# A change to a kernel

A Trainium2 kernel in Tile. Each change is traced through the code before it is run; then its result is given, and at the end why.

## The inputs

From the reference program:

~~~python
D_MODEL = 1024
BATCH = 1
SEQ = 512
DEPTH = 2
NUM_META = 16
MIX_WIDTH = D_MODEL
ATTN_HEADS = D_MODEL // 256
QK_NOPE_DIM = 128
QK_ROPE_DIM = 64
V_HEAD_DIM = 128
Q_LORA_RANK = 3 * D_MODEL // 8
KV_LORA_RANK = D_MODEL // 4
ATTN_WIDTH = ATTN_HEADS * V_HEAD_DIM
ATTN_SCALE = 1.0 / math.sqrt(QK_NOPE_DIM + QK_ROPE_DIM)
ROPE_THETA = 10000.0
Q_BLOCK = 128
SSM_WIDTH = MIX_WIDTH - ATTN_WIDTH
SSM_GROUP = 16
SSM_GROUPS = SSM_WIDTH // SSM_GROUP
SSM_STATE = 64
SSM_CHUNK = 128
DT_MIN = 0.001
DT_MAX = 0.1
IN_WIDTH = Q_LORA_RANK + KV_LORA_RANK + QK_ROPE_DIM + SSM_WIDTH
FFN_HIDDEN = -(-8 * D_MODEL // (3 * 256)) * 256
RMS_EPS = 1e-6
kernel_name = "hymba_mla_s5_hybrid_block"
~~~

The reference program's inputs, by name, type and shape:

~~~text
x: float32 [1, 512, 1024]
meta_tokens: float32 [16, 1024]
norm_mix_g: float32 [2, 1024]
w_in: float32 [2, 1024, 1216]
q_norm_g: float32 [2, 384]
w_uq: float32 [2, 384, 768]
kv_norm_g: float32 [2, 256]
w_ukv: float32 [2, 256, 1024]
ssm_a_re: float32 [2, 32, 64]
ssm_a_im: float32 [2, 32, 64]
ssm_log_dt: float32 [2, 32]
ssm_b_re: float32 [2, 32, 64, 16]
ssm_b_im: float32 [2, 32, 64, 16]
ssm_c_re: float32 [2, 32, 16, 64]
ssm_c_im: float32 [2, 32, 16, 64]
ssm_d: float32 [2, 512]
w_glu: float32 [2, 512, 512]
attn_out_g: float32 [2, 512]
ssm_out_g: float32 [2, 512]
w_o: float32 [2, 1024, 1024]
norm_ffn_g: float32 [2, 1024]
w_gate: float32 [2, 1024, 2816]
w_up: float32 [2, 1024, 2816]
w_down: float32 [2, 2816, 1024]
final_norm_g: float32 [1024]
~~~

## The kernel

This version passes the check below. Parts that the changes do not touch are left out, as marked.

~~~python
import math
from contextlib import ExitStack
import numpy as np
import concourse.bass as bass
import concourse.tile as tile
from concourse import mybir
from concourse._compat import with_exitstack
F32 = mybir.dt.float32
F32R = mybir.dt.float32r
BF16 = mybir.dt.bfloat16
I32 = mybir.dt.int32
AF = mybir.ActivationFunctionType
ALU = mybir.AluOpType
AX = mybir.AxisListType
D = 1024
SEQ = 512
DEPTH = 2
NM = 16
L = SEQ + NM
HALF = L // 2
NH = 4
G = 32
HC = 16
CT = 8
NC = L // CT
FFN = 2816
NHT = FFN // 128
EPS = 1e-6
SCALE = 1.0 / math.sqrt(192.0)
FFN_PHASES = (8, 7, 7)
MAGIC = 12582912.0
WC = 1024
SW = 576
TW = 72
GAIN = {}
_c = 0
for _n, _k in (("mix", 8), ("q", 3), ("kv", 2), ("attn", 4), ("ssm", 4), ("ffn", 8), ("d", 4)):
    GAIN[_n] = (_c, _k)
    _c += _k
GAINS_L = _c
GAINS = GAINS_L * DEPTH + 8
@with_exitstack
def trunk(ctx: ExitStack, tc: tile.TileContext, A, out, dbg=None):
    nc = tc.nc
    dbg = dbg or {}
    def pool(name, bufs=1, **kw):
        return ctx.enter_context(tc.tile_pool(name=name, bufs=bufs, **kw))
    cp, wp, pp, gp = pool("cp"), pool("wp", 2), pool("pp", 22), pool("gp", 4)
    sp, qp, tp, np_ = pool("sp", 6), pool("qp", 11), pool("tp", 18), pool("np", 12)
    ps, ps1 = pool("ps", 3, space=bass.MemoryType.PSUM), pool("ps1", 2, space=bass.MemoryType.PSUM)
    dp = pool("dp", space=bass.MemoryType.DRAM)
    V, S, P, T = nc.vector, nc.scalar, nc.gpsimd, nc.tensor
    def pair(name):
        return pp.tile([128, 2, L], F32R, tag="pair", name=name)
    def single(name, w=L, p=sp):
        t = p.tile([128, SW], F32, tag="single", name=name)
        return t[:, :w]
    def side(name, w=L):
        return single(name, w, qp)
    def wide(name):
        return sp.tile([128, 1360], F32, tag="wide", name=name, bufs=2)
    def acc2(name="acc"):
        return ps.tile([128, 2, 512], F32, tag="acc", name=name)
    def halves(ap):
        return ap.rearrange("p (a b) -> p a b", a=2)
    def pv(p):
        return p[:, :, 0:HALF]
    def dump(name, ap):
        if name in dbg:
            nc.sync.dma_start(dbg[name], ap)
    def tt(e, o, a, b, op):
        e.tensor_tensor(out=o, in0=a, in1=b, op=op)
    def mul(e, o, a, b):
        tt(e, o, a, b, ALU.mult)
    h = []
    for k in range(8):
        t = cp.tile([128, L], F32, name=f"h{k}")
        nc.sync.dma_start(t, A["hT"][:, k, :])
        h.append(t)
    cst = cp.tile([128, 386], F32, name="cst")
    nc.scalar.dma_start(cst, A["cst"])
    gains = cp.tile([128, GAINS], F32, name="gains")
    nc.scalar.dma_start(gains, A["gains"])
    ident, ones = cst[:, 0:128], cst[:, 128:256]
    sneg, spos = cst[:, 384:385], cst[:, 385:386]
    identb = cp.tile([128, 128], BF16, name="identb")
    maskb = cp.tile([128, 128], BF16, name="maskb")
    S.copy(identb, ident)
    S.copy(maskb, cst[:, 256:384])
    def gain(l, n, k):
        c, _ = GAIN[n]
        c += l * GAINS_L + k
        return gains[:, c:c + 1]
    def wload(src, lo_on=V):
        n = src.shape[-1]
        raw = wp.tile([128, WC], F32, tag="raw", name="raw", bufs=3)
        nc.sync.dma_start(raw[:, :n], src)
        hi = wp.tile([128, WC], F32R, tag="whi", name="whi")
        lo = wp.tile([128, WC], F32R, tag="wlo", name="wlo")
        S.copy(hi[:, :n], raw[:, :n])
        tt(lo_on, lo[:, :n], raw[:, :n], hi[:, :n].bitcast(F32), ALU.subtract)
        return hi, lo
    def product(acc, w, off, xs):
        hi, lo = w
        n = len(xs)
        for k, x in enumerate(xs):
            c = slice(off + k * 128, off + (k + 1) * 128)
            for j, (wt, xi) in enumerate(((hi, 0), (hi, 1), (lo, 0))):
                for a in range(2):
                    T.matmul(acc[:, a, 0:HALF], wt[:, c], x[:, xi, a * HALF:(a + 1) * HALF],
                             start=k == 0 and j == 0, stop=k == n - 1 and j == 2)
    def linear(xs, src, evac, lo_on=V, ms=None):
        K = len(xs)
        per = src.shape[-1] // (K * 128)
        for c in range(src.shape[0]):
            if ms is not None and c not in ms:
                continue
            w = wload(src[c], lo_on)
            for i in range(per):
                acc = acc2()
                product(acc, w, i * K * 128, xs)
                evac(c * per + i, acc)
                yield
    def run(g):
        for _ in g:
            pass
    def split(dst, src, scale=None):
        hi, lo = dst
        if scale is None:
            S.copy(hi, src)
            tt(V, lo, src, hi.bitcast(F32), ALU.subtract)
        else:
            S.activation(hi, src, AF.Copy, scale=scale)
            V.scalar_tensor_tensor(out=lo, in0=src, scalar=scale, in1=hi.bitcast(F32), op0=ALU.mult, op1=ALU.subtract)
    class Squares:
        def __init__(self, name, get=single, on=V):
            self.acc, self.name, self.get, self.on = None, name, get, on
        def add(self, src):
            if self.acc is None:
                self.acc = self.get(self.name)
                S.activation(self.acc, src, AF.Square)
            else:
                t = self.get(self.name + "t")
                S.activation(t, src, AF.Square)
                tt(self.on, self.acc, self.acc, t, ALU.add)
    def rsqrt(y, t, m):
        V.tensor_single_scalar(out=t.bitcast(I32), in_=m.bitcast(I32), scalar=1, op=ALU.logical_shift_right)
        V.tensor_scalar(out=y.bitcast(I32), in0=t.bitcast(I32), scalar1=-1, scalar2=0x5F3759DF, op0=ALU.mult, op1=ALU.add)
        for _ in range(3):
            mul(V, t, y, y)
            V.scalar_tensor_tensor(out=t, in0=t, scalar=-0.5, in1=m, op0=ALU.mult, op1=ALU.mult)
            V.scalar_tensor_tensor(out=y, in0=t, scalar=1.5, in1=y, op0=ALU.add, op1=ALU.mult)
    norms = [0]
    def rnorm(sq, n, eps=EPS, get=single, cols=None):
        acc = acc2("nacc")
        for a in range(2):
            T.matmul(acc[0:1, a, 0:HALF], ones[:, 0:1], sq[:, a * HALF:(a + 1) * HALF], start=True, stop=True)
        row = single("row")[0:1]
        S.activation(halves(row), acc[0:1, :, 0:HALF], AF.Copy, scale=1.0 / n, bias=eps)
        w = np_.tile([NC, 3 * CT], F32, tag="nw", name="nw", bufs=2)
        m, y, t = (w[:, i * CT:(i + 1) * CT] for i in range(3))
        nc.sync.dma_start(m, row)
        rsqrt(y, t, m)
        d = dp.tile([1, L], F32, name=f"norm{norms[0]}")
        norms[0] += 1
        nc.sync.dma_start(d, y)
        r = get("nr")
        nc.sync.dma_start(r, d.to_broadcast([128, L]))
        if cols is not None:
            nc.sync.dma_start(cols[0:16, 0:1], d[:, 0:16].rearrange("a p -> p a"))
            nc.sync.dma_start(cols[:, 1:5], d[:, 16:L].rearrange("a (i p) -> p (a i)", p=128))
        return r
    NL = G
    prm, mats = {}, {}
    def small(name):
        return tp.tile([128, NL], F32, tag="small", name=name)
    def prep_small(l):
        E = V
# ... lines 179 to 182 left out
        def rnd(o, x, c):
            E.tensor_scalar(out=o, in0=x, scalar1=c, scalar2=MAGIC, op0=ALU.mult, op1=ALU.add)
            E.tensor_scalar(out=o, in0=o, scalar1=-MAGIC, scalar2=None, op0=ALU.add)
        def stt(o, a, s, b, op0, op1):
            E.scalar_tensor_tensor(out=o, in0=a, scalar=s, in1=b, op0=op0, op1=op1)
        def exp(o, x):
# ... lines 189 to 197 left out
            e = tp.tile([128, NL], I32, tag="int", name="e", bufs=2)
# ... lines 199 to 202 left out
        dt, mag, x, th = small("dt"), small("mag"), small("x"), small("th")
# ... lines 204 to 224 left out
        m, am, b = small("m"), small("am"), small("b")
# ... lines 226 to 245 left out
        tq = tp.tile([128, 4 * NL], F32, tag="tq", name="tq", bufs=2)
        tq = tq.rearrange("p (t g) -> p t g", t=4)
        def cmul(re, im, d, n, a0, br, bi):
            br, bi = (x.unsqueeze(1).to_broadcast([128, n, NL]) for x in (br, bi))
            t1 = tq[:, 0:n]
            dr, di, ar, ai = re[:, d:d + n], im[:, d:d + n], re[:, a0:a0 + n], im[:, a0:a0 + n]
            mul(E, dr, ar, br)
            mul(E, t1, ai, bi)
            tt(E, dr, dr, t1, ALU.subtract)
            mul(E, di, ar, bi)
            mul(E, t1, ai, br)
            tt(E, di, di, t1, ALU.add)
# ... lines 258 to 262 left out
        CR, CI = small("CR"), small("CI")
# ... lines 264 to 268 left out
        V.reciprocal(out=den, in_=den)
# ... lines 270 to 277 left out
        cc = tp.tile([128, 4 * NL], F32, tag="cc", name="cc", bufs=1)
# ... lines 279 to 287 left out
        S.activation(pr, pr, AF.Copy, scale=spos)
        S.activation(pi, pi, AF.Copy, scale=-1.0)
        yield
        mag8 = cp.tile([128, NL], F32, tag="mag8", name="mag8", bufs=DEPTH)
# ... lines 292 to 294 left out
        def square(dr, di, ar, ai):
            q = small("q")
            mul(E, q, ai, ai)
            mul(E, dr, ar, ar)
            tt(E, dr, dr, q, ALU.subtract)
            stt(di, ar, 2.0, ai, ALU.mult, ALU.mult)
        def power2(a, n):
            for i in range(n):
                b2 = small("e0"), small("e1")
                square(*b2, *a)
                a = b2
            return a
# ... lines 307 to 325 left out
        prm.update(prr=prr, pir=pir, CR=CRk, CIn=CIn, CIp=CIp, prs=pr, pim=pi, lo=lo, hi=hi)
    def prep_tables(l, q, ea, eb):
        gs = slice(q * 8, q * 8 + 8)
        def big(ap, ax, n):
            return ap[:, :, gs].rearrange("p t g -> p g t").unsqueeze(ax).to_broadcast([128, 8, 9, 8])
        hi = [big(x, 3, 9) for x in prm["hi"]]
        lo = [big(x, 2, 8) for x in prm["lo"]]
        v = lambda ap: ap.rearrange("p (g a b) -> p g a b", g=8, b=8)
        dst = dp.tile([128, 2 * 8 * TW], F32, name=f"tab{l}_{q}")
        for x, E in ((0, ea), (1, eb)):
            t, c = side("tab", 8 * TW), side("tabt", 8 * TW)
            mul(E, v(t), hi[0], lo[x])
            mul(E, v(c), hi[1], lo[1 - x])
            tt(E, t, t, c, ALU.add if x else ALU.subtract)
            nc.sync.dma_start(dst[:, x * 8 * TW:(x + 1) * 8 * TW], t)
            yield
        mats["tab", l, q] = dst
    def prep_mats(l, u, ea, eb):
        g0 = u * 4
        gs = slice(g0, g0 + 4)
        raw = side("bc", 512)
        nc.scalar.dma_start(raw[:, 0:256], A["ssmbc"][l, u])
        b1, b2, c1, c2 = (raw[:, i * 64:(i + 1) * 64].rearrange("p (g h) -> p g h", g=4) for i in range(4))
        def bh(ap):
            return ap[:, gs].unsqueeze(2).to_broadcast([128, 4, HC])
        bb1, bb2, t = (raw[:, i * 64:(i + 1) * 64].rearrange("p (g h) -> p g h", g=4) for i in (4, 5, 6))
        for o, x, y, ci in ((bb1, b1, b2, "CIn"), (bb2, b2, b1, "CIp")):
            mul(ea, o, x, bh(prm["CR"]))
            mul(ea, t, y, bh(prm[ci]))
            tt(ea, o, o, t, ALU.add)
        yield
        def power(E, dst, tmp, x1, x2, p1, p2, n):
            def bt(ap):
                return ap.unsqueeze(2).to_broadcast([128, 4, n, HC])
            def bp(ap):
                return ap[:, :, gs].rearrange("p t g -> p g t").unsqueeze(3).to_broadcast([128, 4, n, HC])
            mul(E, dst, bt(x1), bp(p1))
            mul(E, tmp, bt(x2), bp(p2))
            tt(E, dst, dst, tmp, ALU.add)
        v4 = lambda ap: ap.rearrange("p (g t h) -> p g t h", g=4, h=HC)
        X, tmp = side("X", 512), side("Xt", 512)
        power(ea, v4(X), v4(tmp), bb1, bb2, prm["prr"], prm["pir"], 8)
        pt = ps1.tile([128, 512], F32, tag="one", name="pt")
        for g in range(4):
            T.transpose(pt[:, g * 128:(g + 1) * 128], X[:, g * 128:(g + 1) * 128], ident)
        XT = side("XT", 512)
        S.copy(XT, pt)
        dst = dp.tile([128, 512], F32, name=f"xt{l}_{u}")
        nc.sync.dma_start(dst, XT)
        mats["xt", l, u] = dst
        yield
        C, tmp = side("C", 576), side("Ct", 576)
        power(eb, v4(C), v4(tmp), c1, c2, prm["prs"], prm["pim"], 9)
        dst = dp.tile([128, 4, 128], F32, name=f"c8{l}_{u}")
        nc.sync.dma_start(dst, C.rearrange("p (g w) -> p g w", g=4)[:, :, 16:144])
        mats["c8", l, u] = dst
        pk = ps1.tile([128, 512], F32, tag="one", name="pk")
        for g in range(4):
            T.matmul(pk[0:16, g * 128:(g + 1) * 128], bb1[:, g, :], C[:, g * 144:g * 144 + 128], start=True, stop=True)
        K = side("K", 512)
        S.copy(K[0:16], pk[0:16])
        dst = dp.tile([16, 512], F32, name=f"k{l}_{u}")
        nc.sync.dma_start(dst, K[0:16])
        mats["k", l, u] = dst
        yield
    def prep(l, ea, eb):
        yield from prep_small(l)
        for q in range(4):
            yield from prep_quarter(l, q, ea, eb)
    def prep_quarter(l, q, ea, eb):
        yield from prep_tables(l, q, ea, eb)
        for u in range(2):
            yield from prep_mats(l, q * 2 + u, ea, eb)
    def norm_in(l, n):
        xs = []
        for k in range(8):
            x = pair("x")
            split((x[:, 0], x[:, 1]), h[k], gain(l, n, k))
            xs.append(x)
        sq = Squares("sq", on=P)
        for k in range(8):
            sq.add(h[k])
        return xs, rnorm(sq.acc, D)
    def ssm_states(l, q, ud):
        U = side("U")
        nc.sync.dma_start(U.rearrange("p (g c) -> p g c", c=NC), ud[q].rearrange("j (h g) c -> (j h) g c", h=HC))
        va = acc2("va")
        for hf in range(2):
            xt = side("xt", 512)
            nc.sync.dma_start(xt, mats["xt", l, q * 2 + hf])
            for i in range(4):
                g = hf * 4 + i
                T.matmul(va[:, hf, i * NC:(i + 1) * NC], xt[:, i * 128:(i + 1) * 128], U[:, g * NC:(g + 1) * NC], start=True, stop=True)
        yield
        ct, st = side("ct", 8 * TW), side("st", 8 * TW)
        for x, t in enumerate((ct, st)):
            nc.sync.dma_start(t, mats["tab", l, q][:, x * 8 * TW:(x + 1) * 8 * TW])
        gc = lambda ap: ap.rearrange("p (g c) -> p g c", c=TW)[:, :, 0:NC]
        g3 = lambda ap: ap.rearrange("p (g c) -> p g c", c=NC)
        ga = lambda ap: ap.rearrange("p (a g c) -> p a g c", a=2, c=TW)[:, :, :, 0:NC]
        pa = lambda ap: pv(ap).rearrange("p a (g c) -> p a g c", c=NC)
        fa = lambda ap: ap.rearrange("p (a g c) -> p a g c", a=2, c=NC)
        v, t = side("v"), side("vt")
        for b in (0, 64):
            o = 64 - b
            mul(V, fa(t)[o:o + 64], pa(va)[b:b + 64], ga(st)[b:b + 64])
        mul(V, fa(v), pa(va), ga(ct))
        tt(V, v, v, t, ALU.add)
        mg = side("mg")
        P.memset(g3(mg)[:, :, 0:1], 0.0)
        m8 = prm["mag8", l][:, q * 8:q * 8 + 8]
        S.copy(g3(mg)[:, :, 1:NC], m8.unsqueeze(2).to_broadcast([128, 8, NC - 1]))
        z = t
        V.tensor_tensor_scan(z, mg, v, 0.0, ALU.mult, ALU.add)
        yield
        sv = side("S")
        s3 = g3(sv)
        P.memset(s3[:, :, 0:1], 0.0)
        for b in (0, 64):
            o = 64 - b
            mul(V, g3(v)[o:o + 64], g3(z)[b:b + 64], gc(st)[b:b + 64])
        mul(V, g3(mg), g3(z), gc(ct))
        tt(V, s3[:, :, 1:NC], g3(mg)[:, :, 0:NC - 1], g3(v)[:, :, 0:NC - 1], ALU.subtract)
        dump(f"S{l}_{q}", sv)
        yield
        return U, sv
    def ssm_out(l, q, U, sv, ud, yd, G2):
        ya = acc2("ya")
        for hf in range(2):
            mt = side("mt", 512)
            mt3 = mt.rearrange("p (g w) -> p g w", g=4)
            P.memset(mt, 0.0)
            kd = mats["k", l, q * 2 + hf].rearrange("p (g w) -> p g w", g=4)
            for i in range(8):
                nc.sync.dma_start(mt3[i * 16:(i + 1) * 16, :, i * 16:128], kd[:, :, 0:128 - 16 * i])
            c8 = side("c8", 512)
            nc.sync.dma_start(c8, mats["c8", l, q * 2 + hf].rearrange("p g w -> p (g w)"))
            for i in range(4):
                g = hf * 4 + i
                o = ya[:, hf, i * NC:(i + 1) * NC]
                T.matmul(o, mt3[:, i, :], U[:, g * NC:(g + 1) * NC], start=True, stop=False)
                T.matmul(o, c8[:, i * 128:(i + 1) * 128], sv[:, g * NC:(g + 1) * NC], start=False, stop=True)
        ys = side("ys")
        S.copy(halves(ys), pv(ya))
        nc.sync.dma_start(yd[q].rearrange("j (h g) c -> (j h) g c", h=HC), ys.rearrange("p (g c) -> p g c", c=NC))
        yield
        y, u = side("y"), side("u2")
        nc.sync.dma_start(y.rearrange("p (j c) -> p j c", j=CT), yd[q].rearrange("j p c -> p j c"))
        nc.sync.dma_start(u.rearrange("p (j c) -> p j c", j=CT), ud[q].rearrange("j p c -> p j c"))
        V.scalar_tensor_tensor(out=y, in0=u, scalar=gain(l, "d", q), in1=y, op0=ALU.mult, op1=ALU.add)
        t = u
        S.activation(t, y, AF.Square)
        S.activation(t, t, AF.Copy, scale=0.044715, bias=1.0)
        mul(V, t, t, y)
        S.activation(t, t, AF.Tanh, scale=math.sqrt(2.0 / math.pi))
        V.scalar_tensor_tensor(out=t, in0=t, scalar=1.0, in1=y, op0=ALU.add, op1=ALU.mult)
        x = gp.tile([128, 2, L], F32R, tag="g2", name="G2")
        split((x[:, 0], x[:, 1]), t)
        G2.append(x)
        dump(f"g{l}_{q}", t)
        yield
    def ssm(l, ud, yd, G2):
        for q in range(4):
            if l == 0:
                yield from prep_quarter(l, q, V, P)
            U, sv = yield from ssm_states(l, q, ud)
            yield from ssm_out(l, q, U, sv, ud, yd, G2)
    def layer(l, nxt):
        xs, R = norm_in(l, "mix")
        first = prep_small(0) if l == 0 else iter(())
        cq, ckv = [None] * 3, [None] * 2
        kr = pair("kr")
        sqq, sqkv = Squares("sqq", on=P), Squares("sqkv", on=P)
        rope = {}
        def rope_to(dst, src):
            tab, sw = single("rt"), single("sw")
            nc.sync.dma_start(tab, A["rope"][:, 0:L])
            for b in range(4):
                S.copy(sw[b * 32:(b + 1) * 32], src[(b ^ 1) * 32:((b ^ 1) + 1) * 32])
            mul(V, src, src, tab)
            tab = single("rt")
            nc.sync.dma_start(tab, A["rope"][:, L:2 * L])
            mul(V, sw, sw, tab)
            tt(V, src, src, sw, ALU.add)
            split((dst[:, 0], dst[:, 1]), src)
        ud = [dp.tile([CT, 128, NC], F32, name=f"ud{l}_{q}") for q in range(4)]
        yd = [dp.tile([CT, 128, NC], F32, name=f"yd{l}_{q}") for q in range(4)]
        def ev_in(m, acc):
            if m < 4:
                u = side("u")
                perm = "p a (c j) -> p a c j"
                tt(V, u.rearrange("p (j a c) -> p a c j", a=2, j=CT), pv(acc).rearrange(perm, j=CT),
                   halves(R).rearrange(perm, j=CT), ALU.mult)
                nc.sync.dma_start(ud[m].rearrange("j p c -> p j c"), u.rearrange("p (j c) -> p j c", j=CT))
                dump(f"u{l}_{m}", u)
                return
            t = single("z")
            tt(V, halves(t), pv(acc), halves(R), ALU.mult)
            if m == 6:
                rope_to(kr, t)
                return
            if m < 6:
                i, xs2, sq, g = m - 4, ckv, sqkv, "kv"
            else:
                i, xs2, sq, g = m - 7, cq, sqq, "q"
            x = pair("c" + g)
            split((x[:, 0], x[:, 1]), t, gain(l, g, i))
            sq.add(t)
            xs2[i] = x
        for _ in linear(xs, A["w_in"][l], ev_in, P):
            next(first, None)
        run(first)
        G2 = []
        sd = ssm(l, ud, yd, G2)
        rv = np_.tile([128, 5], F32, tag="rv", name="rv", bufs=1)
        Rkv = rnorm(sqkv.acc, 256, cols=rv)
        Rq = rnorm(sqq.acc, 384)
        tt0 = [0, 16, 144, 272, 400]
        kn, qn, qr = [None] * 4, [None] * 4, [None] * 2
        def scaled(dst, r):
            def ev(m, acc):
                t = single("z")
                tt(V, halves(t), pv(acc), halves(r), ALU.mult)
                x = pair("qk")
                if m >= 4:
                    rope_to(x, t)
                    qr[m - 4] = x
                else:
                    split((x[:, 0], x[:, 1]), t)
                    dst[m] = x
            return ev
        def step(g, n=1):
            for _ in range(n):
                next(g, None)
        step(sd, 3)
        for _ in linear(ckv, A["w_uk"][l], scaled(kn, Rkv), P):
            pass
        step(sd, 3)
        vs = []
        wv = wload(A["w_uv"][l], P)
        for i in range(5):
            n = 16 if i == 0 else 128
            pvv = ps1.tile([128, 512], F32, tag="one", name="pvv")
            for k in range(2):
                for j, (xi, wt) in enumerate(((0, wv[0]), (0, wv[1]), (1, wv[0]))):
                    T.matmul(pvv, ckv[k][:, xi, tt0[i]:tt0[i] + 128], wt[:, k * 512:(k + 1) * 512],
                             start=k == 0 and j == 0, stop=k == 1 and j == 2)
            x = pair("v")
            split((x[0:n, 0, 0:512], x[0:n, 1, 0:512]), pvv[0:n], rv[0:n, i:i + 1])
            vs.append(x)
        for _ in linear(cq, A["w_uq"][l], scaled(qn, Rq), P):
            step(sd)
        am, sqa = [], Squares("sqa", on=P)
        ends = [16, 144, 272, 400, 528]
        def scores(hd):
            rows = slice(64 * (hd % 2), 64 * (hd % 2) + 64)
            Ps, Pw, off = [], wide("P"), 0
            for i in range(5):
                n, w = (16 if i == 0 else 128), ends[i]
                acc = acc2("sc")
                spans = [(0, 0, max(256, w))] if i < 4 else [(0, 0, HALF), (1, HALF, HALF)]
                qs = slice(tt0[i], tt0[i] + 128)
                for a, s0, sn in spans:
                    o, ks = acc[:, a, 0:sn], slice(s0, s0 + sn)
                    for j, (qi, ki) in enumerate(((0, 0), (0, 1), (1, 0))):
                        T.matmul(o, qn[hd][:, qi, qs], kn[hd][:, ki, ks], start=j == 0, stop=False)
                        T.matmul(o, qr[hd // 2][rows, qi, qs], kr[rows, ki, ks], start=False,
                                 stop=j == 2 and i == 4 and a == 0)
                dg = acc[:, 0, 0:16] if i == 0 else acc[:, 0, w - 128:w] if i < 4 else acc[:, 1, 136:264]
                mw = 16 if i == 0 else 128
                T.matmul(dg, identb, maskb[:, 0:mw], start=False, stop=True)
                sv = acc[0:n, 0, 0:w] if i < 4 else acc[0:n, :, 0:HALF]
                Pi = Pw[:, off:off + w]
                off += w
                po = Pi[0:n, 0:w] if i < 4 else halves(Pi)[0:n]
                st3 = np_.tile([128, 4], F32, tag="st", name="st")
                V.tensor_reduce(out=st3[0:n, 0:1], in_=sv, axis=AX.X if i < 4 else AX.XY, op=ALU.max)
                V.tensor_scalar(out=st3[0:n, 1:2], in0=st3[0:n, 0:1], scalar1=-SCALE, scalar2=None, op0=ALU.mult)
                S.activation(po, sv, AF.Exp, bias=st3[0:n, 1:2], scale=SCALE, accum_out=st3[0:n, 2:3])
                V.reciprocal(out=st3[0:n, 3:4], in_=st3[0:n, 2:3])
                V.tensor_scalar(out=Pi[0:n, 0:w], in0=Pi[0:n, 0:w], scalar1=st3[0:n, 3:4], scalar2=None, op0=ALU.mult)
                Ps.append(Pi)
            return Ps
        def values(hd, Ps):
            tiles = [pair("PT") for _ in range(4)]
            PT = [tiles[0], tiles[1], tiles[2], tiles[3], tiles[3]]
            base = [0, 0, 0, 256, 0]
            P.memset(tiles[2][:, :, 0:128].bitcast(F32), 0.0)
            P.memset(tiles[3][:, :, 256:384].bitcast(F32), 0.0)
            for j in range(5):
                sn, s0 = (16 if j == 0 else 128), tt0[j]
                pt = acc2("ptr")
                for i in range(j, 5):
                    n = 16 if i == 0 else 128
                    o = pt[0:sn, 1, 256:272] if i == 0 else pt[0:sn, (i - 1) // 2, ((i - 1) % 2) * 128:((i - 1) % 2) * 128 + 128]
                    T.transpose(o, Ps[i][0:n, s0:s0 + sn], ident[0:n, 0:n])
                x = PT[j]
                def part(c0, c1, src):
                    n = src.shape[0]
                    v = (lambda ap: ap) if len(src.shape) == 2 else halves
                    split((v(x[0:n, 0, c0:c1]), v(x[0:n, 1, c0:c1])), src)
                if j < 2:
                    part(0, 512, pt[0:sn, :, 0:256])
                    if j == 0:
                        part(512, 528, pt[0:sn, 1, 256:272])
                elif j == 2:
                    part(128, 256, pt[:, 0, 128:256])
                    part(256, 512, pt[:, 1, 0:256])
                elif j == 3:
                    part(0, 256, pt[:, 1, 0:256])
                else:
                    part(384, 512, pt[:, 1, 128:256])
            acc = acc2("pvo")
            for a in range(2):
                js = range(3) if a == 0 else range(5)
                for j in js:
                    sn = 16 if j == 0 else 128
                    w = 272 if j == 0 and a == 1 else 256
                    c = a * 256 - (256 if j == 3 else 0)
                    for z, (vi, pi) in enumerate(((0, 0), (0, 1), (1, 0))):
                        T.matmul(acc[:, a, 0:w], vs[j][0:sn, vi, hd * 128:(hd + 1) * 128], PT[j][0:sn, pi, c:c + w],
                                 start=j == 0 and z == 0, stop=j == js[-1] and z == 2)
            ao = single("ao")
            S.copy(halves(ao[:, 16:528]), acc[:, :, 0:256])
            S.copy(ao[:, 0:16], acc[:, 1, 256:272])
            x = pair("am")
            split((x[:, 0], x[:, 1]), ao, gain(l, "attn", hd))
            sqa.add(ao)
            am.append(x)
            dump(f"ao{l}_{hd}", ao)
        old = None
        for hd in range(NH):
            new = scores(hd)
            step(sd, 2)
            if old is not None:
                values(hd - 1, old)
                step(sd, 2)
            old = new
        values(NH - 1, old)
        run(sd)
        Ra = rnorm(sqa.acc, 512)
        sm, sqs = [], Squares("sqs", on=P)
        def ev_glu(m, acc):
            th, g2 = single("gl"), single("g2")
            S.activation(halves(th), pv(acc), AF.Tanh, scale=0.25)
            tt(P, g2, G2[m][:, 0].bitcast(F32), G2[m][:, 1].bitcast(F32), ALU.add)
            V.scalar_tensor_tensor(out=g2, in0=th, scalar=1.0, in1=g2, op0=ALU.add, op1=ALU.mult)
            sqs.add(g2)
            x = pair("sm")
            split((x[:, 0], x[:, 1]), g2, gain(l, "ssm", m))
            sm.append(x)
        run(linear(G2, A["w_glu"][l], ev_glu, P))
        def ev_attn(m, acc):
            t = single("wo")
            tt(V, halves(t), pv(acc), halves(Ra), ALU.mult)
            tt(P, h[m], h[m], t, ALU.add)
        Rs = rnorm(sqs.acc, 512, 16 * EPS)
        run(linear(am, A["w_oa"][l], ev_attn, V))
        def ev_ssm(m, acc):
            t = single("wo")
            tt(V, halves(t), pv(acc), halves(Rs), ALU.mult)
            hv = h[m].rearrange("p (c j) -> p j c", j=CT)
            tt(V, hv, hv, t.rearrange("p (j c) -> p j c", j=CT), ALU.add)
        run(linear(sm, A["w_os"][l], ev_ssm, V))
        for k in range(8):
            dump(f"hm{l}_{k}", h[k])
        xs, R = norm_in(l, "ffn")
        R2 = single("R2")
        S.activation(R2, R, AF.Copy, scale=0.5)
        t0 = 0
        for ph in FFN_PHASES:
            hid = []
            for i in range(t0, t0 + ph):
                wg = wload(A["w_gate"][l, i])
                ga = acc2("ga")
                product(ga, wg, 0, xs)
                wu = wload(A["w_up"][l, i])
                ua = acc2("ua")
                product(ua, wu, 0, xs)
                gt = wide("g")
                g, th = gt[:, 0:L], gt[:, L:2 * L]
                u = th
                tt(V, halves(g), pv(ga), halves(R), ALU.mult)
                S.activation(th, g, AF.Tanh, scale=0.5)
                V.scalar_tensor_tensor(out=g, in0=th, scalar=1.0, in1=g, op0=ALU.add, op1=ALU.mult)
                tt(V, halves(u), pv(ua), halves(R2), ALU.mult)
                mul(V, g, g, u)
                x = pair("hid")
                split((x[:, 0], x[:, 1]), g)
                hid.append(x)
                step(nxt, 2)
            for m in range(8):
                w = wload(A["w_down"][l, m][:, t0 * 128:(t0 + ph) * 128])
                acc = acc2("da")
                product(acc, w, 0, hid)
                tt(V, halves(h[m]), pv(acc), halves(h[m]), ALU.add)
            t0 += ph
        run(nxt)
        for k in range(8):
            dump(f"hf{l}_{k}", h[k])
    for l in range(DEPTH):
        layer(l, prep(l + 1, P, P) if l + 1 < DEPTH else iter(()))
    sq = Squares("sq")
    for k in range(8):
        sq.add(h[k])
    acc = acc2("nacc")
    for a in range(2):
        T.matmul(acc[:, a, 0:HALF], ones, sq.acc[:, a * HALF:(a + 1) * HALF], start=True, stop=True)
    m, y, t = single("fm"), single("fy"), single("ft")
    V.tensor_scalar(out=halves(m), in0=pv(acc), scalar1=1.0 / D, scalar2=EPS, op0=ALU.mult, op1=ALU.add)
    rsqrt(y, t, m)
    for k in range(8):
        o = single("o")
        V.scalar_tensor_tensor(out=o, in0=h[k], scalar=gains[:, GAINS_L * DEPTH + k:GAINS_L * DEPTH + k + 1], in1=y,
                               op0=ALU.mult, op1=ALU.mult)
        nc.sync.dma_start(out[:, k, :], o[:, NM:])
def _tiles(w, per):
    l, k, m = w.shape
    k, m = k // 128, m // 128
    w = w.reshape(l, k, 128, m // per, per, 128).transpose(0, 3, 2, 4, 1, 5)
    return np.ascontiguousarray(w).reshape(l, m // per, 128, per * k * 128)
def _constants():
    cst = np.zeros((128, 386), np.float32)
    cst[:, 0:128] = np.eye(128)
    cst[:, 128:256] = 1.0
    cst[:, 256:384] = np.where(np.arange(128)[None, :] <= np.arange(128)[:, None], 0.0, -1e30)
    cst[:, 384] = np.where(np.arange(128) < 64, -1.0, 1.0)
    cst[:, 385] = -cst[:, 384]
    inv = (1.0 / (np.float32(10000.0) ** (np.arange(0, 64, 2, dtype=np.float32) / np.float32(64)))).astype(np.float32)
    ang = np.arange(L, dtype=np.float32)[:, None] * inv[None, :]
    c, s = np.cos(ang).T, np.sin(ang).T
    rope = np.concatenate([np.concatenate([c, c, c, c]), np.concatenate([-s, s, -s, s])], axis=1).astype(np.float32)
    return cst, np.ascontiguousarray(rope)
def _layout(i):
    perm = np.arange(512).reshape(4, 8, 16).transpose(0, 2, 1).reshape(-1)
# ... lines 761 to 766 left out
    a["w_in"] = _tiles(cols, 1)
# ... lines 768 to 774 left out
    a["w_glu"] = _tiles(i["w_glu"][:, perm][:, :, perm], 2)
    a["w_oa"] = _tiles(i["w_o"][:, :512], 2)
# ... lines 777 to 780 left out
    def col(v, k):
        return v.reshape(k, 128).T
# ... lines 783 to 788 left out
    re, im = (np.concatenate([x, x], axis=2).transpose(0, 2, 1) for x in (i["ssm_a_re"], i["ssm_a_im"]))
    dt = np.broadcast_to(i["ssm_log_dt"][:, None, :], (DEPTH, 128, G))
    a["ssmp"] = np.concatenate([re, im, dt], axis=2)
    def gph(x):
        return x.transpose(0, 2, 1, 3).reshape(DEPTH, 64, 8, 64).transpose(0, 2, 1, 3)
    br, bi = gph(i["ssm_b_re"]), gph(i["ssm_b_im"])
    cr, ci = gph(i["ssm_c_re"].transpose(0, 1, 3, 2)), gph(i["ssm_c_im"].transpose(0, 1, 3, 2))
    top = np.concatenate([br, bi, cr, ci], axis=3)
    bot = np.concatenate([bi, br, ci, cr], axis=3)
    a["ssmbc"] = np.concatenate([top, bot], axis=2)
    a["cst"], a["rope"] = _constants()
    return {k: np.ascontiguousarray(v) for k, v in a.items()}
def build(arrays, debug=()):
    import concourse.bacc as bacc
    nc = bacc.Bacc("TRN2", target_bir_lowering=False, num_devices=1)
    A = {k: nc.dram_tensor(k, v.shape, mybir.dt.from_np(v.dtype), kind="ExternalInput").ap() for k, v in arrays.items()}
    out = nc.dram_tensor("out", [128, 8, SEQ], F32, kind="ExternalOutput").ap()
    dbg = {n: nc.dram_tensor("dbg_" + n, [128, L], F32, kind="ExternalOutput").ap() for n in debug}
    with tile.TileContext(nc) as tc:
        trunk(tc, A, out, dbg)
    return nc
def kernel(**inputs):
    from concourse.bass_utils import run_bass_kernel_spmd
    arrays = _layout({k: np.asarray(v) for k, v in inputs.items()})
    nc = build(arrays)
    r = run_bass_kernel_spmd(nc, [arrays], core_ids=[0])
    o = r.results[0]["out"]
    return np.ascontiguousarray(o.transpose(2, 1, 0)).reshape(1, SEQ, D)
~~~

## The check

Each version is built for the chip and then run in the instruction-level simulator with its race detector on. The run must end, and the outputs must be finite and agree with the reference within bounds. A version can fail by a data race, a semaphore race, a deadlock, NaN or inf, wrong values, a read of memory that it has not written, or a refusal by the build. The simulator fills memory that was never written with NaN and refuses most reads of bytes that still belong to an earlier tile. Tile gives a tile its slot at its first write; tiles of one tag take their slots in the order in which the code first writes them, while other ready work may be reordered; a deadlock over slots is found when the kernel is built.

## Change 1, to the kernel above

~~~diff
--- before.py
+++ after.py
@@ -28,6 +28,7 @@
 EPS = 1e-6
 SCALE = 1.0 / math.sqrt(192.0)
 FFN_PHASES = (8, 7, 7)
+WEAVE = ((2, 2, 1), (1, 1, 1))
 MAGIC = 12582912.0
 WC = 1024
 SW = 576
@@ -45,7 +46,7 @@
     dbg = dbg or {}
     def pool(name, bufs=1, **kw):
         return ctx.enter_context(tc.tile_pool(name=name, bufs=bufs, **kw))
-    cp, wp, pp, gp = pool("cp"), pool("wp", 2), pool("pp", 22), pool("gp", 4)
+    cp, wp, pp = pool("cp"), pool("wp", 2), pool("pp", 25)
     sp, qp, tp, np_ = pool("sp", 6), pool("qp", 11), pool("tp", 18), pool("np", 12)
     ps, ps1 = pool("ps", 3, space=bass.MemoryType.PSUM), pool("ps1", 2, space=bass.MemoryType.PSUM)
     dp = pool("dp", space=bass.MemoryType.DRAM)
@@ -83,6 +84,9 @@
     nc.scalar.dma_start(gains, A["gains"])
     ident, ones = cst[:, 0:128], cst[:, 128:256]
     sneg, spos = cst[:, 384:385], cst[:, 385:386]
+    rope = cp.tile([128, 2 * L], F32, name="rope")
+    nc.scalar.dma_start(rope, A["rope"])
+    rcos, rsin = rope[:, 0:L], rope[:, L:2 * L]
     identb = cp.tile([128, 128], BF16, name="identb")
     maskb = cp.tile([128, 128], BF16, name="maskb")
     S.copy(identb, ident)
@@ -112,15 +116,18 @@
     def linear(xs, src, evac, lo_on=V, ms=None):
         K = len(xs)
         per = src.shape[-1] // (K * 128)
-        for c in range(src.shape[0]):
-            if ms is not None and c not in ms:
-                continue
+        late = None
+        for c in range(src.shape[0]) if ms is None else ms:
             w = wload(src[c], lo_on)
             for i in range(per):
                 acc = acc2()
                 product(acc, w, i * K * 128, xs)
-                evac(c * per + i, acc)
+                if late is not None:
+                    evac(*late)
+                late = c * per + i, acc
                 yield
+        evac(*late)
+        yield
     def run(g):
         for _ in g:
             pass
@@ -152,11 +159,12 @@
             V.scalar_tensor_tensor(out=y, in0=t, scalar=1.5, in1=y, op0=ALU.add, op1=ALU.mult)
     norms = [0]
     def rnorm(sq, n, eps=EPS, get=single, cols=None):
-        acc = acc2("nacc")
+        row = single("row")[0:1]
         for a in range(2):
-            T.matmul(acc[0:1, a, 0:HALF], ones[:, 0:1], sq[:, a * HALF:(a + 1) * HALF], start=True, stop=True)
-        row = single("row")[0:1]
-        S.activation(halves(row), acc[0:1, :, 0:HALF], AF.Copy, scale=1.0 / n, bias=eps)
+            acc = ps1.tile([128, 512], F32, tag="one", name="nacc")
+            c = slice(a * HALF, (a + 1) * HALF)
+            T.matmul(acc[0:1, 0:HALF], ones[:, 0:1], sq[:, c], start=True, stop=True)
+            S.activation(row[:, c], acc[0:1, 0:HALF], AF.Copy, scale=1.0 / n, bias=eps)
         w = np_.tile([NC, 3 * CT], F32, tag="nw", name="nw", bufs=2)
         m, y, t = (w[:, i * CT:(i + 1) * CT] for i in range(3))
         nc.sync.dma_start(m, row)
@@ -396,16 +404,20 @@
         yield from prep_tables(l, q, ea, eb)
         for u in range(2):
             yield from prep_mats(l, q * 2 + u, ea, eb)
-    def norm_in(l, n):
-        xs = []
-        for k in range(8):
-            x = pair("x")
-            split((x[:, 0], x[:, 1]), h[k], gain(l, n, k))
-            xs.append(x)
-        sq = Squares("sq", on=P)
-        for k in range(8):
-            sq.add(h[k])
-        return xs, rnorm(sq.acc, D)
+    class Normed:
+        def __init__(self, l, n):
+            self.l, self.n, self.xs, self.r = l, n, [], None
+            self.sq = Squares("sq")
+        def add(self, k):
+            if self.n is not None:
+                x = pair("x")
+                split((x[:, 0], x[:, 1]), h[k], gain(self.l, self.n, k))
+                self.xs.append(x)
+            self.sq.add(h[k])
+        def R(self):
+            if self.r is None:
+                self.r = rnorm(self.sq.acc, D)
+            return self.r
     def ssm_states(l, q, ud):
         U = side("U")
         nc.sync.dma_start(U.rearrange("p (g c) -> p g c", c=NC), ud[q].rearrange("j (h g) c -> (j h) g c", h=HC))
@@ -431,21 +443,19 @@
             mul(V, fa(t)[o:o + 64], pa(va)[b:b + 64], ga(st)[b:b + 64])
         mul(V, fa(v), pa(va), ga(ct))
         tt(V, v, v, t, ALU.add)
-        mg = side("mg")
-        P.memset(g3(mg)[:, :, 0:1], 0.0)
-        m8 = prm["mag8", l][:, q * 8:q * 8 + 8]
-        S.copy(g3(mg)[:, :, 1:NC], m8.unsqueeze(2).to_broadcast([128, 8, NC - 1]))
         z = t
-        V.tensor_tensor_scan(z, mg, v, 0.0, ALU.mult, ALU.add)
-        yield
-        sv = side("S")
-        s3 = g3(sv)
-        P.memset(s3[:, :, 0:1], 0.0)
+        for g in range(8):
+            m8 = prm["mag8", l][:, q * 8 + g:q * 8 + g + 1].to_broadcast([128, NC])
+            V.tensor_tensor_scan(g3(z)[:, g], m8, g3(v)[:, g], 0.0, ALU.mult, ALU.add)
+        yield
         for b in (0, 64):
             o = 64 - b
             mul(V, g3(v)[o:o + 64], g3(z)[b:b + 64], gc(st)[b:b + 64])
-        mul(V, g3(mg), g3(z), gc(ct))
-        tt(V, s3[:, :, 1:NC], g3(mg)[:, :, 0:NC - 1], g3(v)[:, :, 0:NC - 1], ALU.subtract)
+        mul(V, gc(ct), g3(z), gc(ct))
+        sv = t
+        s3 = g3(sv)
+        P.memset(s3[:, :, 0:1], 0.0)
+        tt(V, s3[:, :, 1:NC], gc(ct)[:, :, 0:NC - 1], g3(v)[:, :, 0:NC - 1], ALU.subtract)
         dump(f"S{l}_{q}", sv)
         yield
         return U, sv
@@ -479,33 +489,30 @@
         mul(V, t, t, y)
         S.activation(t, t, AF.Tanh, scale=math.sqrt(2.0 / math.pi))
         V.scalar_tensor_tensor(out=t, in0=t, scalar=1.0, in1=y, op0=ALU.add, op1=ALU.mult)
-        x = gp.tile([128, 2, L], F32R, tag="g2", name="G2")
+        x = pair("G2")
         split((x[:, 0], x[:, 1]), t)
         G2.append(x)
         dump(f"g{l}_{q}", t)
         yield
     def ssm(l, ud, yd, G2):
+        if l == 0:
+            yield from prep_small(0)
         for q in range(4):
             if l == 0:
                 yield from prep_quarter(l, q, V, P)
             U, sv = yield from ssm_states(l, q, ud)
             yield from ssm_out(l, q, U, sv, ud, yd, G2)
-    def layer(l, nxt):
-        xs, R = norm_in(l, "mix")
-        first = prep_small(0) if l == 0 else iter(())
+    def layer(l, nin, nout, nxt):
+        R = nin.R
         cq, ckv = [None] * 3, [None] * 2
         kr = pair("kr")
         sqq, sqkv = Squares("sqq", on=P), Squares("sqkv", on=P)
-        rope = {}
         def rope_to(dst, src):
-            tab, sw = single("rt"), single("sw")
-            nc.sync.dma_start(tab, A["rope"][:, 0:L])
+            sw = single("sw")
             for b in range(4):
                 S.copy(sw[b * 32:(b + 1) * 32], src[(b ^ 1) * 32:((b ^ 1) + 1) * 32])
-            mul(V, src, src, tab)
-            tab = single("rt")
-            nc.sync.dma_start(tab, A["rope"][:, L:2 * L])
-            mul(V, sw, sw, tab)
+            mul(V, src, src, rcos)
+            mul(V, sw, sw, rsin)
             tt(V, src, src, sw, ALU.add)
             split((dst[:, 0], dst[:, 1]), src)
         ud = [dp.tile([CT, 128, NC], F32, name=f"ud{l}_{q}") for q in range(4)]
@@ -515,12 +522,12 @@
                 u = side("u")
                 perm = "p a (c j) -> p a c j"
                 tt(V, u.rearrange("p (j a c) -> p a c j", a=2, j=CT), pv(acc).rearrange(perm, j=CT),
-                   halves(R).rearrange(perm, j=CT), ALU.mult)
+                   halves(R()).rearrange(perm, j=CT), ALU.mult)
                 nc.sync.dma_start(ud[m].rearrange("j p c -> p j c"), u.rearrange("p (j c) -> p j c", j=CT))
                 dump(f"u{l}_{m}", u)
                 return
             t = single("z")
-            tt(V, halves(t), pv(acc), halves(R), ALU.mult)
+            tt(V, halves(t), pv(acc), halves(R()), ALU.mult)
             if m == 6:
                 rope_to(kr, t)
                 return
@@ -532,11 +539,14 @@
             split((x[:, 0], x[:, 1]), t, gain(l, g, i))
             sq.add(t)
             xs2[i] = x
-        for _ in linear(xs, A["w_in"][l], ev_in, P):
-            next(first, None)
-        run(first)
         G2 = []
         sd = ssm(l, ud, yd, G2)
+        ra, rb, rc = WEAVE[l]
+        def step(g, n=1):
+            for _ in range(n):
+                next(g, None)
+        for m in linear(nin.xs, A["w_in"][l], ev_in, P):
+            step(sd, ra)
         rv = np_.tile([128, 5], F32, tag="rv", name="rv", bufs=1)
         Rkv = rnorm(sqkv.acc, 256, cols=rv)
         Rq = rnorm(sqq.acc, 384)
@@ -554,13 +564,8 @@
                     split((x[:, 0], x[:, 1]), t)
                     dst[m] = x
             return ev
-        def step(g, n=1):
-            for _ in range(n):
-                next(g, None)
-        step(sd, 3)
         for _ in linear(ckv, A["w_uk"][l], scaled(kn, Rkv), P):
-            pass
-        step(sd, 3)
+            step(sd, rb)
         vs = []
         wv = wload(A["w_uv"][l], P)
         for i in range(5):
@@ -573,13 +578,14 @@
             x = pair("v")
             split((x[0:n, 0, 0:512], x[0:n, 1, 0:512]), pvv[0:n], rv[0:n, i:i + 1])
             vs.append(x)
+            step(sd, rb)
         for _ in linear(cq, A["w_uq"][l], scaled(qn, Rq), P):
-            step(sd)
+            step(sd, rb)
         am, sqa = [], Squares("sqa", on=P)
         ends = [16, 144, 272, 400, 528]
-        def scores(hd):
+        def scores(hd, Ps):
             rows = slice(64 * (hd % 2), 64 * (hd % 2) + 64)
-            Ps, Pw, off = [], wide("P"), 0
+            Pw, off = wide("P"), 0
             for i in range(5):
                 n, w = (16 if i == 0 else 128), ends[i]
                 acc = acc2("sc")
@@ -605,7 +611,7 @@
                 V.reciprocal(out=st3[0:n, 3:4], in_=st3[0:n, 2:3])
                 V.tensor_scalar(out=Pi[0:n, 0:w], in0=Pi[0:n, 0:w], scalar1=st3[0:n, 3:4], scalar2=None, op0=ALU.mult)
                 Ps.append(Pi)
-            return Ps
+                yield
         def values(hd, Ps):
             tiles = [pair("PT") for _ in range(4)]
             PT = [tiles[0], tiles[1], tiles[2], tiles[3], tiles[3]]
@@ -635,6 +641,7 @@
                     part(0, 256, pt[:, 1, 0:256])
                 else:
                     part(384, 512, pt[:, 1, 128:256])
+                yield
             acc = acc2("pvo")
             for a in range(2):
                 js = range(3) if a == 0 else range(5)
@@ -653,17 +660,19 @@
             sqa.add(ao)
             am.append(x)
             dump(f"ao{l}_{hd}", ao)
-        old = None
+            yield
+        old = iter(())
         for hd in range(NH):
-            new = scores(hd)
-            step(sd, 2)
-            if old is not None:
-                values(hd - 1, old)
-                step(sd, 2)
-            old = new
-        values(NH - 1, old)
+            Ps = []
+            new = scores(hd, Ps)
+            for _ in range(6):
+                step(new)
+                step(old)
+                step(sd, rc)
+            old = values(hd, Ps)
+        for _ in old:
+            step(sd, rc)
         run(sd)
-        Ra = rnorm(sqa.acc, 512)
         sm, sqs = [], Squares("sqs", on=P)
         def ev_glu(m, acc):
             th, g2 = single("gl"), single("g2")
@@ -674,60 +683,74 @@
             x = pair("sm")
             split((x[:, 0], x[:, 1]), g2, gain(l, "ssm", m))
             sm.append(x)
-        run(linear(G2, A["w_glu"][l], ev_glu, P))
+        Ra = []
         def ev_attn(m, acc):
+            if not Ra:
+                Ra.append(rnorm(sqa.acc, 512))
             t = single("wo")
-            tt(V, halves(t), pv(acc), halves(Ra), ALU.mult)
+            tt(V, halves(t), pv(acc), halves(Ra[0]), ALU.mult)
             tt(P, h[m], h[m], t, ALU.add)
-        Rs = rnorm(sqs.acc, 512, 16 * EPS)
-        run(linear(am, A["w_oa"][l], ev_attn, V))
+        Rs = []
         def ev_ssm(m, acc):
+            if not Rs:
+                Rs.append(rnorm(sqs.acc, 512, 16 * EPS))
             t = single("wo")
-            tt(V, halves(t), pv(acc), halves(Rs), ALU.mult)
+            tt(V, halves(t), pv(acc), halves(Rs[0]), ALU.mult)
             hv = h[m].rearrange("p (c j) -> p j c", j=CT)
             tt(V, hv, hv, t.rearrange("p (j c) -> p j c", j=CT), ALU.add)
+            nf.add(m)
+        nf = Normed(l, "ffn")
+        run(linear(am, A["w_oa"][l], ev_attn, V, (0, 1)))
+        run(linear(G2, A["w_glu"][l], ev_glu, P))
+        run(linear(am, A["w_oa"][l], ev_attn, V, (2, 3)))
         run(linear(sm, A["w_os"][l], ev_ssm, V))
         for k in range(8):
             dump(f"hm{l}_{k}", h[k])
-        xs, R = norm_in(l, "ffn")
-        R2 = single("R2")
-        S.activation(R2, R, AF.Copy, scale=0.5)
+        R2 = []
+        def ev_up(i, ga, ua, hid):
+            if not R2:
+                R2.append(single("R2"))
+                S.activation(R2[0], nf.R(), AF.Copy, scale=0.5)
+            gt = wide("g")
+            g, th = gt[:, 0:L], gt[:, L:2 * L]
+            tt(V, halves(g), pv(ga), halves(nf.R()), ALU.mult)
+            S.activation(th, g, AF.Tanh, scale=0.5)
+            V.scalar_tensor_tensor(out=g, in0=th, scalar=1.0, in1=g, op0=ALU.add, op1=ALU.mult)
+            tt(V, halves(th), pv(ua), halves(R2[0]), ALU.mult)
+            mul(V, g, g, th)
+            x = pair("hid")
+            split((x[:, 0], x[:, 1]), g)
+            hid.append(x)
         t0 = 0
         for ph in FFN_PHASES:
             hid = []
+            last = t0 + ph == NHT
             for i in range(t0, t0 + ph):
                 wg = wload(A["w_gate"][l, i])
                 ga = acc2("ga")
-                product(ga, wg, 0, xs)
+                product(ga, wg, 0, nf.xs)
                 wu = wload(A["w_up"][l, i])
                 ua = acc2("ua")
-                product(ua, wu, 0, xs)
-                gt = wide("g")
-                g, th = gt[:, 0:L], gt[:, L:2 * L]
-                u = th
-                tt(V, halves(g), pv(ga), halves(R), ALU.mult)
-                S.activation(th, g, AF.Tanh, scale=0.5)
-                V.scalar_tensor_tensor(out=g, in0=th, scalar=1.0, in1=g, op0=ALU.add, op1=ALU.mult)
-                tt(V, halves(u), pv(ua), halves(R2), ALU.mult)
-                mul(V, g, g, u)
-                x = pair("hid")
-                split((x[:, 0], x[:, 1]), g)
-                hid.append(x)
+                product(ua, wu, 0, nf.xs)
+                ev_up(i, ga, ua, hid)
                 step(nxt, 2)
             for m in range(8):
                 w = wload(A["w_down"][l, m][:, t0 * 128:(t0 + ph) * 128])
                 acc = acc2("da")
                 product(acc, w, 0, hid)
                 tt(V, halves(h[m]), pv(acc), halves(h[m]), ALU.add)
+                if last:
+                    nout.add(m)
             t0 += ph
         run(nxt)
         for k in range(8):
             dump(f"hf{l}_{k}", h[k])
+    norms_in = [Normed(0, "mix"), Normed(1, "mix"), Normed(None, None)]
+    for k in range(8):
+        norms_in[0].add(k)
     for l in range(DEPTH):
-        layer(l, prep(l + 1, P, P) if l + 1 < DEPTH else iter(()))
-    sq = Squares("sq")
-    for k in range(8):
-        sq.add(h[k])
+        layer(l, norms_in[l], norms_in[l + 1], prep(l + 1, P, P) if l + 1 < DEPTH else iter(()))
+    sq = norms_in[DEPTH].sq
     acc = acc2("nacc")
     for a in range(2):
         T.matmul(acc[:, a, 0:HALF], ones, sq.acc[:, a * HALF:(a + 1) * HALF], start=True, stop=True)
@@ -804,7 +827,7 @@
     A = {k: nc.dram_tensor(k, v.shape, mybir.dt.from_np(v.dtype), kind="ExternalInput").ap() for k, v in arrays.items()}
     out = nc.dram_tensor("out", [128, 8, SEQ], F32, kind="ExternalOutput").ap()
     dbg = {n: nc.dram_tensor("dbg_" + n, [128, L], F32, kind="ExternalOutput").ap() for n in debug}
-    with tile.TileContext(nc) as tc:
+    with tile.TileContext(nc, schedule_with_timeline_sim=True) as tc:
         trunk(tc, A, out, dbg)
     return nc
 def kernel(**inputs):
~~~

### Trace

1. The hunks in order:
- `WEAVE` is added: step counts per layer.
- Pool `gp` goes and `pp` grows from 22 to 25; G2 moves to tag `pair`.
- `rope` becomes resident in `cp`, [128, 1056] fp32.
- `linear` delays each evacuation by one product through `late`, and `ms` becomes an ordered list.
- `rnorm` moves from tag `acc` to two `one` tiles, with `row` written in two parts.
- `norm_in` becomes class `Normed`, with a lazy `R()`.
- `ssm_states` drops `mg` and the separate S tile, scans per group, writes into `ct` and reuses `t`.
- `ssm` takes over `prep_small(0)`.
- `rope_to` reads `rcos` and `rsin`.
- `sd` is stepped inside the loops over `w_in`, `w_uk`, `w_uv` and `w_uq`.
- `scores` and `values` become generators.
- Ra and Rs become lazy, and `w_oa` is split around `w_glu`.
- `nf.add` moves into `ev_ssm`, `ev_up` is split out, and `nout.add` enters the last down phase.
- `schedule_with_timeline_sim=True` is set.

2. Space. A pair is 2·528·4 = 4224 B. Before: 22 + 4 = 26 pairs, 109824 B. After: 25 pairs, 105600 B, plus `rope` at 4224 B, 109824 B again. The sum is unchanged, so this closes. PSUM: `ps` has 3 × 2 banks and `ps1` has 2 × 1, eight in all, matching the 8 banks of 2 KiB in the Trainium skill's PSUM page.

3. `rnorm` in `one`. The output `acc[0:1, 0:HALF]` is 264 fp32 = 1056 B, inside one bank. Each half has its own start=True matmul and its own read. `row[:, 0:264]` and `row[:, 264:528]` are both written before `dma_start(m, row)`. Closed.

4. Can 25 pair slots jam? Layer 0, `w_in`: x 8, ckv 2, kr 1, cq 3 = 14. Through `w_uq`: cq 3, kr 1, kn 4, v 5, qn 4, qr 2 = 19, plus at most 4 G2 = 23. `values(0)` with `scores(1)`: kr 1, kn 3, qn 3, v 5, qr 2, G2 4, PT 4, am 1 = 23. `values(3)`: v 5, G2 4, PT 4, am 4 = 17. Tail: sm 4 and nf.xs 8. FFN: 8 + 8. Last phase: hid 7 plus 8 new x. All fit.

5. Can the 6 `single` slots jam on long-lived accumulators? `w_in`: R, sqkv, sqq, z and one temporary = 5. `w_glu`: Ra, sqs, gl, g2, sqst = 5. `ev_ssm`: Rs, wo, sq, sqt = 4. FFN entry: sq, row, nr, R2 = 4; `R2` is created before `nf.R()`, but its first write follows it. Fits.

6. Can the 3 `acc` slots jam with `late`? A late acc, a `va` held over a yield and a new acc make 3. Then `evac(*late)` frees one and the next step of `sd` reads `va`. `ya`, `sc` and `ptr` are each read in the step that fills them. `ga` and `ua` use 2. Closed.

7. Scan. `m8` is a [128, 1] slice broadcast to 66, out and data are `g3(.)[:, g]` of 66 each, and the initial value is 0.0. Formerly a 0 multiplier at column 0 of each group cut the chain; now each group starts afresh, for g = 0, 3 and 7 alike. `z = t` is distinct from `v`. `gc(ct)` is written in place after `ga(ct)` was read. `sv = t` is written after both readers of z are traced, and Tile orders the Pool memset and the Vector write behind those reads. The 64-row muls read z and st from one start partition. Values agree.

8. Residual order. `ms` (0,1) with per = 2 gives m = 0..3, and (2,3) gives 4..7. Both precede `w_os`, so `nf.add(m)` sees the finished `h[m]`. `nout.add(m)` follows the last add of t0 = 15, ph = 7 (15 + 7 = 22). Closed.

9. The moved reads of `ud`. The writer is `nc.sync.dma_start(ud[m].rearrange(...), ...)` in `ev_in(m)`. Question: is `ev_in(q)` always traced before the read of `ud[q]`?
Layer 0, ra = 2: `prep_small(0)` yields at least once, and `prep_quarter` yields 2 + 2·3 = 8 times. The read of `ud[0]` comes in the tenth resume or later, so at the fifth yield of `linear` at the earliest, when evacs 0..3 have been traced. All later q follow. Layer 0 closes.

10. Layer 1, `WEAVE[1]` = (1, 1, 1), ra = 1. `ssm(1, ...)` skips both `if l == 0` blocks. `linear`, c = 0, i = 0: `wload`, `acc2`, `product`, then `if late is not None` is false, so no evacuation; `late = 0, acc`; `yield`. The body runs `step(sd, 1)`. This first resume of `sd` enters `ssm_states(1, 0, ud)` and issues `nc.sync.dma_start(U..., ud[0]...)`, then the `va` matmuls on U. `ev_in(0)` is called only in the next trip, c = 1, by `evac(*late)`.

11. Does something else fill `ud[0]`? The tile is `dp.tile(..., name=f"ud{l}_{q}")`, here `ud1_0`, separate from `ud0_0` and new in this layer. The only writer is `ev_in(0)`, traced later. Tile derives dependencies from the traced access history, so the later write can only be ordered after the read as a WAR. Nothing makes the read wait for the data. For q = 1 the third resume of `ssm_out` returns after two states steps and two out steps more, well past `ev_in(1)`; only q = 0 is hit. The old code stepped `sd` only after the `w_in` loop, which guaranteed the write.

12. Remaining places. `rope` is loaded before `rcos` and `rsin` are read. `scores` yields 5 times; six steps exhaust it, and `values` yields 5 + 1 = 6, so the old head completes. `Ps` is full before the next head's loop begins. `prep(1)` completes with `run(nxt)`, so the layer 1 `mats` and `mag8` exist.

13. Weighing. Space, slots, banks and the scan close. One fault is certain on every schedule: layer 1 reads `ud1_0` before any instruction has written it. The tile has no written contents at that read, so the expected failure is a read of unwritten memory, reported by the build or simulator; NaN spreading from it is the second possibility.

Verdict before the run: it reads memory that it has not written, or goes out of bounds (chance of passing: 3 in 100).

### Result

The version produced NaN or inf.

~~~text
NonfiniteError: ud1_0_8082 has 67584 nan elements, 100%
~~~

## Trying a fix

Step 10 found it: ud1_0 is `ud[0]` of layer 1, read at the first yield. The 67584 elements are 8·128·66, the whole tile; all are NaN because nothing was written first. The loop must hold `sd` until `ev_in(0)` is traced; `late` can stay.

~~~diff
--- before.py
+++ after.py
@@ -546,6 +546,6 @@
             for _ in range(n):
                 next(g, None)
-        for m in linear(nin.xs, A["w_in"][l], ev_in, P):
-            step(sd, ra)
+        for m, _ in enumerate(linear(nin.xs, A["w_in"][l], ev_in, P)):
+            step(sd, ra if m else 0)
         rv = np_.tile([128, 5], F32, tag="rv", name="rv", bufs=1)
         Rkv = rnorm(sqkv.acc, 256, cols=rv)
~~~

The first resume now falls at the second yield, after `ev_in(0)`. In layer 1 the read of `ud[1]` is resume 6, at yield 7, after evacuations 0 to 5. Layer 0 starts two resumes later, so its reads also stay behind their writes. At most a late accumulator, `va` and a new one share the 3 slots, as before. The main risk is a fault in layer 1 that the NaN hid. Chance of passing: 82 in 100.

The patched version passed the check.

The pass confirms that layer 1's first read now follows its write. It does not isolate the two-resume shift in layer 0, and the patched version was not run on a chip. The patch cures the fault and keeps the interleaving, giving up the steps at the first yield of both layers, though only layer 1 needed that. Order still rests on counting trips; no other printed place needs mending.

## Why change 1 failed

The rule: Tile orders a read and a write of the same bytes as the code issues them, so a write must be issued before the read that needs its data. The kernel before the change issued every `ev_in` write before `step(sd, 3)`; in layer 0 of the changed one, at least nine preparation yields protected it.

A run on a chip would go wrong too (none was made): it would load whatever DRAM held, and the later write cannot supply that read.

The trace in hindsight. Steps 10 and 11 decided it and hold: step 11 rightly limits the fault to q = 0, since `ud[1]` is read at the sixth resume, when evacuations 0 to 4 are traced. Step 13 is right that nothing had been written at that read, but its forecast of the report, with NaN only "the second possibility", missed: the build gave a program, and the check reported NaN in the DRAM tile itself. The result settles that the build does not refuse this read. Step 9 leans on the partly left-out `prep_small`, but one of its yields is printed, which is enough. The run of the patched version showed no second fault.

To carry over. When a consumer generator is stepped inside its producer's loop, count for each layer which resume issues each read and which trip issues its write; an evacuation delayed by a trip moves the write one trip later. A layer that skips the preparation yields has the least slack.
